# A change to a kernel

A Trainium2 kernel in raw Bass. Each change is traced through the code before it is run; then its result is given, and at the end why.

## The inputs

From the reference program:

~~~python
D_MODEL = 1024
BATCH = 1
SEQ = 256
DEPTH = 2
HEAD_DIM = 64
N_HEADS_A = D_MODEL // (2 * HEAD_DIM)
N_HEADS_B = D_MODEL // (2 * HEAD_DIM)
N_HEADS_C = D_MODEL // (2 * HEAD_DIM)
A_WIDTH = N_HEADS_A * HEAD_DIM
B_WIDTH = N_HEADS_B * HEAD_DIM
HYB_IN = 3 * A_WIDTH + 3 * B_WIDTH + N_HEADS_B
DIFF_QK = 2 * N_HEADS_C * HEAD_DIM
DIFF_V = N_HEADS_C * 2 * HEAD_DIM
D_FF = 2816
CONV_WIDTH = 3
ROPE_THETA = 10000.0
DILATED_PATTERNS = ((128, 1), (512, 4), (2048, 16))
BLOCK_Q = 128
NORM_EPS = 1e-6
SUBLN_EPS = 1e-5
N_EVEN = (DEPTH + 1) // 2
N_ODD = DEPTH // 2
CHUNK = 64
Q_BLOCK = 128
EPS = 1e-6
A_HEADS = 8
A_NOPE = 64
A_ROPE = 32
A_VDIM = 64
A_QLORA = 256
A_KVLORA = 128
B_HEADS = 4
B_DIM = 64
POOL_WINDOWS = (2, 4, 8, 16)
POOL_CH = 64
A_WIDTH_2 = A_HEADS * A_VDIM
B_WIDTH_2 = B_HEADS * B_DIM
C_WIDTH = len(POOL_WINDOWS) * POOL_CH
D_MIX = A_WIDTH_2 + B_WIDTH_2 + C_WIDTH
A_IN = A_QLORA + A_KVLORA + A_ROPE
B_IN = 3 * B_WIDTH_2
D_IN = A_IN + B_IN + C_WIDTH
def setup_inputs(seed=0):
    out = dict(first_inputs(seed))
    for name, value in second_inputs(seed + 1).items():
        if name != "x":
            out[name + "_2"] = value
    return out
def setup_inputs(seed=0):
    import zlib
    import numpy as np
    out = dict(_drawn_inputs(seed))
    spreads = {}
    factors = {'q_norm_g_2': 5.3,
     'kv_norm_g_2': 3.049,
     'final_g_2': 21.821,
     'pool_scale_2': 2.824,
     'b_group_2': 15.222}
    for name, (base, spread) in spreads.items():
        noise = np.random.default_rng([zlib.crc32(name.encode()), seed]).standard_normal(out[name].shape)
        drawn = base * np.exp(spread * noise) if base else spread * noise
        out[name] = __import__('jax').numpy.asarray(drawn.astype(out[name].dtype))
    for name, factor in factors.items():
        out[name] = (out[name] * factor).astype(out[name].dtype)
    return out
~~~

## The kernel

This version passes the check below. Parts that the changes do not touch are left out, as marked.

~~~python
import math
import numpy as np
import concourse.bass as bass
from concourse import mybir
from contextlib import ExitStack
F32 = mybir.dt.float32
F32R = mybir.dt.float32r
ALU = mybir.AluOpType
ACT = mybir.ActivationFunctionType
AX = mybir.AxisListType
P = 128
S = 256
NT = S // P
D = 1024
KT = D // P
HD = 64
DFF = 2816
FT = DFF // P
NFB = FT // 2
NE = 32
# ... lines 21 to 23 left out
LAYERS = 2
CH = 2048
RING = 3
AHEAD = 2
NEG = -1e30
EPS = 1e-6
# ... lines 30 to 36 left out
C_HYB_OUT = C_HYB + 12
C_FFN = [C_HYB_OUT + 4, 0]
C_DIFF = C_FFN[0] + 3 * NFB
C_DIFF_OUT = C_DIFF + 12
C_FFN[1] = C_DIFF_OUT + 4
C_LAYER = [C_FFN[1] + 3 * NFB, 0]
# ... lines 43 to 47 left out
S_LAYER = [C_LAYER[0], C_LAYER[0] + C_MOE]
# ... lines 49 to 52 left out
NPAIR = NE // 2
# ... lines 54 to 80 left out
    at, out = 0, {}
# ... lines 82 to 104 left out
T_L0, T_L0O, T_F0, T_L1, T_L1O, T_F1 = range(6)
def t_layer(l, j):
    return 6 + 4 * l + j
def build(nc, x, stream, router, small, const, fgain, out):
    es = ExitStack()
    with es:
        def sb(name, shape, dt=F32):
            return es.enter_context(nc.sbuf_tensor(name, shape, dt))
        def sem(name):
            return es.enter_context(nc.semaphore(name))
# ... lines 115 to 120 left out
        tok = sb("tok", [P, NT, D])
        xh_at = -(-nc.sbuf_base // 32) * 32
        xh = sb("x_high", [P, KT, S], F32R)
        xl = sb("x_low", [P, KT, S], F32R)
# ... lines 125 to 134 left out
        qk_tok = sb("qk_tok", [P, NT, 512])
        rope_a_at = -(-nc.sbuf_base // 32) * 32
        rope_a = sb("rope_a", [P, NT, 512])
        rope_b_at = -(-nc.sbuf_base // 32) * 32
        rope_b = sb("rope_b", [P, NT, 512])
# ... lines 140 to 161 left out
        fg = sb("final_gain", [P, D])
        ssq = sb("ssq", [P, NT, 2])
        rstd = sb("rstd", [P, NT])
        msq = sb("msq", [P, 16])
        cssq = sb("c_ssq", [P, 4])
        crs = sb("c_rstd", [P, 4])
# ... lines 168 to 173 stand in the diff
        f_w = [s[:, i * S:(i + 1) * S] for s, i in ((spare_c, 1), (spare_c, 2), (spare_s, 0), (spare_s, 1),
                                                    (spare_c, 0), (spare_s, 2))]
        rope_flat, stick_flat = (a[:, :, :].rearrange("p t d -> p (t d)") for a in (rope_a, sT))
# ... lines 177 to 184 left out
        def over(name, shape, dt, at):
            return nc.alloc_sbuf_tensor_at(name, shape, dt, offset=at)
        half_at = [[(ring_at if i < 9 else ch_at - 9 * 4 * CH) + (2 * i + half) * 2 * CH for half in range(2)] for i in range(12)]
        half_at += [[tok_at, tok_at + 2 * CH], [probs_at + 4 * CH, qk_tok_at], [fg_at, rope_a_at]]
        half_at += [[rope_b_at, probs_at + 2 * CH], [xh_at + 4 * CH, xh_at + 6 * CH]]
        in_one = [half_at[i][1] == half_at[i][0] + 2 * CH for i in range(SLOTS)]
        whole = {i: over(f"expert_part{i}", [P, CH], F32, half_at[i][0]) for i in range(SLOTS) if in_one[i]}
# ... lines 192 to 198 stand in the diff
        pos, share_over = kept[:, 0:NT * LANES], kept[:, NT * LANES:]
        xg = [over(f"slots_x{i}", [P, KT, 4 * CAP], F32, xh_at + i * 4 * KT * 4 * CAP) for i in range(2)]
        pick = over("pick", [P, 2, NT, 4 * CAP], F32R, probs_at)
        spread = over("spread", [P, 3, NT, P], F32R, sm_at)
# ... lines 203 to 209 left out
        router_wh, router_wl = (sb(f"router_{n}", [P, KT * (NG + NE)], F32R) for n in ("high", "low"))
# ... lines 211 to 213 left out
        B = [es.enter_context(nc.psum_tensor(f"bank{i}", [P, 512], F32)) for i in range(8)]
        x_in = [sem(f"x_in{t}") for t in range(NT)]
        head_in, const_in, small_in, fg_in, out_done = map(sem, (
            "const_head_in", "const_in", "small_in", "fg_in", "out_done"))
        half_in = [[sem(f"chunk_in{i}_{part}") for part in range(2)] for i in range(RING)]
        w_high, w_low, chunk_used = map(sem, ("w_high_ready", "w_low_ready", "chunk_used"))
        ssq_ready, rstd_ready, tok_ready = map(sem, ("ssq_ready", "rstd_ready", "tok_ready"))
        pool_step = sem("pool_step")
        t_done, t_high, t_low = map(sem, ("t_done", "t_high_ready", "t_low_ready"))
        h_ready, bank_done = sem("h_ready"), sem("bank_done")
        dve_step, act_step = sem("dve_step"), sem("act_step")
        qk_tok_ready, qk_tr, qkT_ready, v_ready = map(sem, ("qk_tok_ready", "qk_transposed", "qkT_ready", "v_ready"))
        rows_done, fmask_ready = sem("forget_rows_done"), sem("forget_mask_ready")
        f_z, f_neg, f_ln, negc_ready = map(sem, ("forget_z_ready", "forget_neg_ready", "forget_ln_ready", "neg_c_ready"))
        s_done, nm_ready, p_ready, p_tr, pT_ready, pv_done, o_done = map(sem, (
            "scores_done", "neg_max_ready", "probs_ready", "probs_transposed", "probsT_ready", "pv_done", "o_done"))
        hss_ready, hrs_ready, lam_sum, lam_exp = map(sem, ("head_ssq_ready", "head_rstd_ready", "lam_sum", "lam_exp"))
        conv_init, conv_ready, silu_ready, hid_ready, g_high, g_low = map(sem, (
            "conv_init", "conv_ready", "silu_ready", "hid_ready", "hid_high_ready", "hid_low_ready"))
# ... lines 233 to 238 stand in the diff
        lanes_ready, place_done, pick_ready, turner_ready, spread_done, spread_ready, comb_ready, route_ready = map(sem, (
            "lanes_ready", "places_done", "pick_ready", "turner_ready", "spread_done", "spread_ready", "combine_ready",
            "route_ready"))
        tok_high_ready, tok_low_ready, gx_done, x_even, x_odd = map(sem, (
            "tok_high_ready", "tok_low_ready", "slots_gathered", "slots_even_ready", "slots_odd_ready"))
        ys_half_done, ys_high_ready, ys_ready, sc_done = map(sem, (
            "result_half_done", "result_high_ready", "result_ready", "scatter_done"))
        over_turn = [sem(f"overflow_turn{l}") for l in range(LAYERS)]
        over_in = [sem(f"overflow_chunk_in{l}") for l in range(LAYERS)]
        c_ssq_ready, c_rstd_ready, c_tok_ready, mla_group, mla_q_copied = map(sem, (
            "c_ssq_ready", "c_rstd_ready", "c_tok_ready", "mla_group_done", "mla_q_copied"))
        z_done, na_ready, nexp_ready, ln_ready, sp_ready, cum_done, d_ready, a_ready, spv_done = map(sem, (
            "stick_z_done", "stick_na_ready", "stick_exp_ready", "stick_ln_ready", "stick_sp_ready", "stick_cum_done",
            "stick_d_ready", "stick_a_ready", "stick_pv_done"))
        pool_d, pool_dT, pool_y = map(sem, ("pool_d_done", "pool_dT_ready", "pool_y_done"))
        router_in, router_high, router_low = map(sem, ("router_in", "router_high_ready", "router_low_ready"))
        r_products = sem("router_products_done")
        r_biased, r_done, r_sub, r_exp, r_dif, r_exp2 = map(sem, (
            "router_biased", "router_done", "router_sub_ready", "router_exp_ready", "router_dif_ready", "router_exp2_ready"))
        block = es.enter_context(nc.Block())
        def cs(name, a=0, b=None):
            lo, hi = CONST[name]
            return con[:, lo + a:hi if b is None else lo + b]
        def ps(name, a=0, b=None):
            lo, hi = SMALL[name]
            return sml[:, lo + a:hi if b is None else lo + b]
        ident = cs("ident")
        @block.sync
        def _(sync):
# ... lines 268 to 289 left out
            def load_part(l, i):
# ... lines 291 to 316 left out
                for half in range(2):
                    lo = half * CH // 2
                    sync.dma_start(slot[at][half], stream[c][:, lo:lo + CH // 2]).then_inc(slot_in[at][half], 16)
            sync.wait_ge(w_low, 2)
            for l in range(LAYERS):
# ... lines 322 to 327 stand in the diff
                for i in FIRST_LOADS:
# ... lines 329 to 332 left out
        def _(pool):
            step = [0]
            def link(ins):
                step[0] += 1
                ins.then_inc(pool_step, 1)
# ... lines 338 to 343 stand in the diff
                for t in range(NT):
                    pool.wait_ge(ssq_ready, 4 * norm[0] - 3 + order.index((t, 1)))
                    link(nc.gpsimd.tensor_scalar(msq[:, t:t + 1], ssq[:, t, 0:1], ssq[:, t, 1:2], EPS, ALU.add, ALU.add))
                    nc.gpsimd.tensor_tensor(rstd[:, t:t + 1], msq[:, t:t + 1], cs("minus_half", 0, 1), ALU.pow)\
                        .then_inc(rstd_ready, 1)
# ... lines 349 to 352 left out
            for j in range(8):
# ... lines 354 to 356 left out
                nc.gpsimd.tensor_tensor(hrs[:, cols], msq[:, cols], cs("minus_half", 0, 2), ALU.pow).then_inc(hrs_ready, 1)
                if j < 7:
                    pool.wait_ge(hrs_ready, j + 1)
                    o = tok[:, :, j * P:(j + 1) * P]
                    nc.gpsimd.tensor_tensor(o, o, hrs[:, cols].unsqueeze(2).broadcast_to([P, NT, P]), ALU.mult)\
# ... lines 362 to 375 stand in the diff
                with pool.If(pool.value_load(route_i[0:1, 0:1], min_val=0, max_val=1)):
                    for e in range(NE):
                        pool.wait_ge(over_turn[l], 3 + 12 * e if e else 1)
                        for j, c in enumerate((expert_up(l, e), expert_up(l, e) + 1, expert_down(l, e))):
                            pool.dma_start(over_chunk[j][:, :], stream[c]).then_inc(over_in[l], 16)
            rms()
        @block.scalar
        def _(act):
            step = [0]
            norm = [0]
            def link(ins):
                step[0] += 1
                ins.then_inc(act_step, 1)
                act.wait_ge(act_step, step[0])
            def split(c, off=0):
                u = c % RING
                if S_LAYER[1] <= c < S_LAYER[1] + RING:
                    act.wait_ge(part_used, last_part(RING + u) + 1)
                if c >= RING or not isinstance(off, int):
                    act.wait_ge(chunk_used, off * RING + (c - RING + 1))
                n = WIDTH.get(c, CH) // 2
                for half in range(2):
# ... lines 398 to 405 stand in the diff
                        act.wait_ge(x_in[t], 16)
                    cols = slice(half * 512, half * 512 + 512)
                    nc.scalar.activation(tok[:, t, cols], h[:, t, cols], ACT.Square, scale=float(D) ** -0.5,
                                         accum_out=ssq[:, t, half:half + 1]).then_inc(ssq_ready, 1)
            def high(q, dst, gain, free):
                act.wait_ge(chunk_used, free) if free else None
                for k in range(T_TILES[q]):
                    b, at = t_place(k)
                    act.wait_ge(t_done, T_BANK_BASE[q] + b + 1)
                    if at:
                        act.wait_ge(t_low, T_BASE[q] + k - 1)
                    nc.scalar.activation(dst[:, k, :], B[4 + b][:, at * S:at * S + S], ACT.Copy, scale=gain(k)).then_inc(t_high, 1)
            def one(k):
                return cs("ones", 0, 1)
            def qkT_copy(n, dst, tile, rows=P):
                for t in range(NT):
                    act.wait_ge(qk_tr, 2 * n + t + 1)
# ... lines 423 to 432 stand in the diff
                        act.wait_ge(p_tr, first + a - 1)
# ... lines 434 to 441 left out
            def head_squares(a):
                if a % 2 and a >= 3:
                    j = (a - 3) // 2
                    act.wait_ge(o_done, 16 + 2 * j + 2)
                    for t in range(NT):
                        ins = nc.scalar.activation(gate[:, t, j % 2 * P:(j % 2 + 1) * P],
# ... lines 448 to 454 stand in the diff
                    if 1 <= g <= 4:
                        n = qk_first + g - 1
                        qkT_copy(n, (qT, kT)[(g - 1) % 2], 4 * ((g - 1) // 2))
                    if g == 5:
# ... lines 459 to 465 stand in the diff
            def glu(l):
                c0 = C_FFN[l]
                nc_b, nc_w = SMALL["conv_b"][0] + l * FT, SMALL["conv_w"][0] + l * 3 * FT
                def tile(f, fi, u, c, off, lookahead):
                    act.wait_ge(chunk_used, off * RING + (c + 1))
# ... lines 471 to 474 left out
                    nc.scalar.activation(conv[:, u, :], B[4 + u][:, 0:S], ACT.Identity, bias=bcol,
                                         scale=wcol).then_inc(conv_init, 1)
# ... lines 477 to 480 left out
                def high_part(fi, u, buf, free):
# ... lines 482 to 484 left out
                    nc.scalar.activation(gh[:, buf, u, :], hid[:, u, :], ACT.Copy).then_inc(g_high, 1)
# ... lines 486 to 503 left out
            def moe(l):
# ... lines 505 to 512 left out
                def spread_copy(q):
                    act.wait_ge(spread_done, q0 + q + 1)
                    turned = B[1 if q else 2][:, 0:NT * (P + 2 * NE)].rearrange("p (t n) -> p t n", t=NT)
                    nc.scalar.activation(spread[:, q % 3, :, :], turned[:, :, 0:P], ACT.Copy).then_inc(spread_ready, 1)
# ... lines 517 to 521 left out
                for p in range(NPAIR):
# ... lines 523 to 527 left out
                    if p % 2 and q + 1 < NQUAD:
                        spread_copy(q + 1)
# ... lines 530 to 535 stand in the diff
                        if half == 0:
                            act.wait_ge(ys_half_done, q0 + q + 1)
# ... lines 538 to 543 left out
                with act.If(overflow):
                    turn_is = over_turn[l]
                    act.wait_ge(turn_is, 2)
                    for k in range(KT):
                        ins = nc.scalar.activation(xg[0][:, k, :], B[k // 2][:, (k % 2) * S:(k % 2 + 1) * S], ACT.Copy,
                                                   scale=ps("norm2_g", l * KT + k, l * KT + k + 1))
                    ins.then_inc(turn_is, 1)
                    with act.Fori(0, NE) as e:
                        for t in range(NT):
                            act.wait_ge(turn_is, e * 12 + (4 + 6 * t))
                            nc.scalar.activation(m_gate[:, :], B[0][:, 0:DE], ACT.Silu).then_inc(turn_is, 1)
                            act.wait_ge(turn_is, e * 12 + (7 + 6 * t))
                            nc.scalar.activation(hidT[:, :, :], B[1][:, 0:2 * P].rearrange("p (k s) -> p k s", k=2), ACT.Copy)\
# ... lines 557 to 563 stand in the diff
            act.wait_ge(small_in, 16)
            high(T_L0, xh, lambda k: ps("attn_g", k, k + 1), 0)
            split(1)
            split(AHEAD)
# ... lines 568 to 575 left out
            high(T_L0O, xh, one, C_HYB_OUT)
            plain(C_HYB_OUT, 3)
            rms(1, True)
# ... lines 579 to 589 stand in the diff
            plain(C_DIFF_OUT, 3)
            rms(3, True)
# ... lines 592 to 603 stand in the diff
                        ins = nc.scalar.activation(c_tok[:, t, a:b], B[t][:, a:b], ACT.Square,
                                                   accum_out=cssq[:, 2 * t + j:2 * t + j + 1])
                ins.then_inc(c_ssq_ready, 1)
                plain(c0 + 2, 2)
                high(t_layer(l, 1), ch, lambda k: ps("c_g", l * 3 + k, l * 3 + k + 1), c0)
# ... lines 609 to 615 stand in the diff
                        nc.scalar.activation(x[:, i, :], x[:, i, :], function, **kw).then_inc(done, 1)
                def mla_plain(i, at, with_v):
# ... lines 618 to 620 left out
                    for t in range(NT):
                        src = B[first + t][:, 0:512 if with_v else 384].rearrange("p (a d) -> p a d", a=4)
                        if with_v:
                            nc.scalar.activation(v[:, t, 256 * (i % 2):256 * (i % 2) + 256].rearrange("p (a d) -> p a d", a=4),
                                                 src[:, :, HD:2 * HD], ACT.Copy).then_inc(v_ready, 1)
                        nc.scalar.activation(mla_tok[i % 2][:, t, :].rearrange("p (a d) -> p a d", a=4)[:, :, 0:HD],
                                             src[:, :, 0:HD], ACT.Copy).then_inc(mla_q_copied, 1)
# ... lines 628 to 654 left out
                nc.scalar.activation(router_wh[:, :], router_raw, ACT.Copy).then_inc(router_high, 1)
# ... lines 656 to 658 left out
                for t in range(NT):
                    nc.scalar.activation(tok_high[:, t, :], tok[:, t, :], ACT.Copy).then_inc(tok_high_ready, 1)
# ... lines 661 to 665 left out
        def _(dve):
            step = [0]
            tt, ts, stt = nc.vector.tensor_tensor, nc.vector.tensor_scalar, nc.vector.scalar_tensor_tensor
            def link(ins):
# ... lines 670 to 681 stand in the diff
            def plain(c0, n):
                for c in range(c0, c0 + n):
                    split(c + AHEAD)
            def normed(n):
                dve.wait_ge(rstd_ready, 2 * n + 1)
                ts(tok[:, 0, :], h[:, 0, :], rstd[:, 0:1], None, ALU.mult).then_inc(tok_ready, 1)
                dve.wait_ge(rstd_ready, 2 * n + 2)
                for half in range(2):
                    cols = slice(half * 512, half * 512 + 512)
                    ts(tok[:, 1, cols], h[:, 1, cols], rstd[:, 1:2], None, ALU.mult).then_inc(tok_ready, 1)
            def low(q, dst, hi, gain):
                for k in range(T_TILES[q]):
                    b, at = t_place(k)
                    dve.wait_ge(t_high, T_BASE[q] + k + 1)
                    stt(dst[:, k, :], B[4 + b][:, at * S:at * S + S], gain(k), hi[:, k, :].bitcast(F32),
# ... lines 697 to 722 stand in the diff
                    dve.wait_ge(s_done, first + a + 1)
                    if a >= 2:
                        dve.wait_ge(p_ready, first + a - 1)
                    for t, lo, hi in ((0, 0, 128), (1, 128, 384)):
                        nc.vector.tensor_tensor_reduce(
                            sm[:, a % 2, lo:hi], B[score_bank + a % score_banks][:, lo:hi], masks(a)[:, lo:hi], -scale, 3e38,
                            ALU.add, ALU.min, nmax[:, a, t:t + 1]).then_inc(nm_ready, 1)
                def probs(a):
# ... lines 731 to 736 left out
                    if diff and a % 2:
                        dve.wait_ge(dve_step, step[0])
                        step[0] += 1
                        ts(rden[:, a, :], rden[:, a, :], lamb[:, 6:7], None, ALU.mult).then_inc(dve_step, 1)
# ... lines 741 to 798 left out
            def glu(l):
# ... lines 800 to 819 left out
                with dve.Fori(0, (NFB - 1) // 2) as i:
                    for j in range(2):
                        c = c0 + 2 + 3 * j
                        split(c + AHEAD, i * 2)
                        split(c + 1 + AHEAD, i * 2)
# ... lines 825 to 831 stand in the diff
            def route(l):
                A3 = lambda j, n: rw[:, j, 0:NT * n].rearrange("p (t e) -> p t e", t=NT)
# ... lines 834 to 845 left out
                def token_low(t):
                    dve.wait_ge(tok_high_ready, NT * l + t + 1)
                    tt(tok_low[:, t, :], tok[:, t, :], tok_high[:, t, :].bitcast(F32), ALU.subtract).then_inc(tok_low_ready, 1)
# ... lines 849 to 852 left out
                ts(rT, B[0][0:n, 0:S], bias, None, ALU.add).then_inc(r_biased, 1)
# ... lines 854 to 892 left out
                parts = [turner[:, :, P:].rearrange("p t (e x) -> p t e x", x=2)[:, :, :, x] for x in range(2)]
# ... lines 894 to 902 left out
            def moe(l):
# ... lines 904 to 909 left out
                def combined(q):
                    dve.wait_ge(spread_ready, q0 + q + 1)
                    turned = B[1 if q else 2][:, 0:NT * (P + 2 * NE)].rearrange("p (t n) -> p t n", t=NT)
                    for half in range(2):
                        rows, at = slice(half * CAP, (half + 1) * CAP), P + 2 * (4 * q + 2 * half)
                        parts = turned[rows, :, at:at + 4].rearrange("p t (i x) -> p i t x", i=2)
                        ins = nc.vector.tensor_reduce(comb[rows, 2 * q:2 * q + 2], parts, AX.XY, ALU.add)
                    ins.then_inc(comb_ready, 1)
                def add():
# ... lines 919 to 935 left out
                for p in range(NPAIR):
                    q, g = p // 2, p // 4
# ... lines 938 to 943 stand in the diff
                        slots_odd(g + 1, p % 4, B[1])
                    for half in range(2 * (p % 2)):
# ... lines 946 to 951 stand in the diff
                dve.wait_ge(route_ready, l + 1)
# ... lines 953 to 968 left out
                nc.vector.engine_nop().then_inc(h_ready, 4)
            def gained(n, ready):
                dve.wait_ge(fg_in, 16 * ready)
                for t in range(NT):
                    dve.wait_ge(rstd_ready, 2 * n + t + 1)
                    stt(h[:, t, :], h[:, t, :], rstd[:, t:t + 1], fg[:, :], ALU.mult, ALU.mult).then_inc(h_ready, 2)
# ... lines 975 to 988 left out
            ts(gain_sub[:, :], ps("subln"), 1.0 - LAM_INIT, None, ALU.mult).then_inc(lam_sum, 1)
            dve.wait_ge(const_in, 16)
            dve.wait_ge(f_z, 1)
            stt(f_w[1], f_w[0], -1.0, f_w[0], ALU.mult, ALU.min).then_inc(f_neg, 1)
# ... lines 993 to 999 left out
            def forget_masks(first):
                for i in range(first, first + 4):
# ... lines 1002 to 1005 left out
                    tt(forget_mask[i][:, P:384], rows, cs("causal", P, 384), ALU.add).then_inc(fmask_ready, 1)
            def projections(c0, qk_first, kinds, start, between=None):
                for g in range(6):
                    c = c0 + 2 * g
                    split(c + AHEAD)
                    if g == 5:
                        start()
                    split(c + 1 + AHEAD)
                    if between is not None and g in (2, 3):
                        between(4 * (g - 2))
                    if g < 4:
                        kinds(g, qk_first + g, c + 1, 2 * (g % 2))
            def kinds0(g, n, c, banks):
                if g < 2:
                    rope(n, c, banks, *(("cos_q", "sin_q"), ("cos_k", "sin_k"))[g])
# ... lines 1021 to 1027 stand in the diff
            dve.wait_ge(fmask_ready, 8)
            rest()
            nc.vector.engine_nop().then_inc(tok_ready, 2)
            low(T_L0O, xl, xh, one)
            out_projection(C_HYB_OUT)
            normed(1)
# ... lines 1034 to 1041 stand in the diff
            start, rest = attention(16, 16, lambda a: cs("causal"), 1.0, P, True, None, 0, 6, 4)
            projections(C_DIFF, 4, kinds1, start)
            rest()
            last_head_norm()
            low(T_L1O, xl, xh, lambda k: gain_sub[:, 0:1])
            out_projection(C_DIFF_OUT)
            normed(3)
# ... lines 1049 to 1075 stand in the diff
                        dve.wait_ge(z_done, 4 * l + i + 1)
                        link(tt(zm[:, i, :], B[4 + i % 2][:, 0:384], cs("strict"), ALU.add))
                        stt(sw[:, i, :], zm[:, i, :], -1.0, zm[:, i, :], ALU.mult, ALU.min).then_inc(na_ready, 1)
                def mla_rotated(i):
                    first = MLA_BANKS[i]
                    for t in range(NT):
                        dve.wait_ge(mla_q_copied, 8 * l + 2 * i + t + 1)
                        src = B[first + t][:, 0:384].rearrange("p (a d) -> p a d", a=4)
                        a = rope_a[:, t, 0:128].rearrange("p (a d) -> p a d", a=4)
                        b = rope_b[:, t, 0:128].rearrange("p (a d) -> p a d", a=4)
                        co = cs("cos_m", 32 * t, 32 * t + 32).unsqueeze(1).broadcast_to([P, 4, 32])
                        si = cs("sin_m", 32 * t, 32 * t + 32).unsqueeze(1).broadcast_to([P, 4, 32])
# ... lines 1088 to 1108 left out
                for i in range(4):
                    dve.wait_ge(ln_ready, 4 * l + i + 1)
                    stt(sw[:, i, :], zm[:, i, :], 0.0, sw[:, i, :], ALU.max, ALU.add).then_inc(sp_ready, 1)
                mla_shared(0)
# ... lines 1113 to 1118 stand in the diff
                        scale = ps("pool_scale", l * 256, l * 256 + 256).unsqueeze(1).broadcast_to([P, NT, 256])
                        tt(tok[:, :, 768:1024], B[6][:, :].rearrange("p (t d) -> p t d", t=NT), scale, ALU.mult)
                        dve.wait_ge(spv_done, l + 1)
                        nc.vector.tensor_copy(tok[:, :, 512:768], B[7][:, :].rearrange("p (t d) -> p t d", t=NT))
# ... lines 1123 to 1125 left out
                nc.vector.engine_nop().then_inc(tok_ready, 2)
# ... lines 1127 to 1137 left out
        def _(pe):
# ... lines 1139 to 1143 left out
            def low_half(c, half, off=0):
                pe.wait_ge(w_low, off * (2 * RING) + (2 * c + half + 1))
# ... lines 1146 to 1163 left out
            def narrow(high, low, width, o, q):
                for k in range(KT):
                    lo = k * width
                    pe.wait_ge(t_low, T_BASE[q] + k + 1)
                    ins = product(o[0:width, 0:S], high[:, lo:lo + width], low[:, lo:lo + width], xh[:, k, :], xl[:, k, :],
                                  k == 0, k == KT - 1)
                return ins
# ... lines 1171 to 1188 stand in the diff
                pe.wait_ge(tok_ready if sem is None else sem, need)
# ... lines 1190 to 1216 left out
            def projections(c0, n0, q, start, between=None):
                for g in range(6):
                    if g == 1:
                        pe.wait_ge(f_z, 1)
                    if g in (2, 3):
                        pe.wait_ge(qk_tok_ready, 2 * (n0 + g - 2) + 2)
                    if g in (4, 5):
                        pe.wait_ge(qk_tok_ready, 2 * (n0 + g - 2) + 2)
                    b = 2 * (g % 2)
                    for j in group(c0 + 2 * g, 2, [B[b][:, :], B[b + 1][:, :]], 512, q if g == 0 else None):
                        if j == 0 and 1 <= g <= 4:
                            qk_transposes(n0 + g - 1)
                        if j == 0 and g in (2, 3) and between is not None:
                            between(4 * (g - 2))
                        if j == 0 and g == 5:
                            pe.wait_ge(qkT_ready, 2 * (n0 + 4))
                            pe.wait_ge(v_ready, n0 + 2)
                            start()
# ... lines 1235 to 1499 left out
            toks = [0]
# ... lines 1501 to 1511 left out
            pe.wait_ge(v_ready, 4)
            rest()
            pe.wait_ge(const_in, 16)
            transposes(T_L0O, tok, tokens_ready())
# ... lines 1516 to 1522 stand in the diff
            rest()
            transposes(T_L1O, tok, tokens_ready())
            out_projection(C_DIFF_OUT, T_L1O)
            normed_transposes(T_F1)
            glu(1)
            for l in range(LAYERS):
# ... lines 1529 to 1535 stand in the diff
                for j in group(c0 + 4, 2, [B[0][:, :], B[1][:, :]], G2W):
                    if j == 0:
                        transposes(t_layer(l, 1), c_tok, 2 * l + 2, 3, c_tok_ready)
# ... lines 1539 to 1650 left out
def _constants():
# ... lines 1652 to 1674 left out
    cos, sin = np.cos(ang).astype(f), np.sin(ang).astype(f)
    cos, sin = np.concatenate([cos, cos], 1), np.concatenate([-sin, sin], 1)
# ... lines 1677 to 1682 left out
    cos, sin = np.cos(ang).astype(f), np.sin(ang).astype(f)
# ... lines 1684 to 1700 left out
def _stream(a):
# ... lines 1702 to 1707 left out
    def columns(c, w, groups):
# ... lines 1709 to 1713 left out
    halves = [(0, 512), (512, 1024)]
# ... lines 1715 to 1731 left out
        c0 = C_LAYER[l]
# ... lines 1733 to 1747 left out
def _small(a):
# ... lines 1749 to 1752 left out
    def columns(w):
# ... lines 1754 to 1785 left out
~~~

## The check

Each version is built for the chip and then run in the instruction-level simulator with its race detector on. The run must end, and the outputs must be finite and agree with the reference within bounds. A version can fail by a data race, a semaphore race, a deadlock, NaN or inf, wrong values, a read of memory that it has not written, or a refusal by the build. The simulator fills memory that was never written with NaN and refuses most reads of bytes that still belong to an earlier tile.

## Change 1, to the kernel above

~~~diff
--- before.py
+++ after.py
@@ -168,6 +168,9 @@
         hss = sb("head_ssq", [P, 16])
         hrs = sb("head_rstd", [P, 16])
         gain_sub = sb("gain_sub", [P, 1])
+        fg_col = sb("final_gain_columns", [P, KT])
+        first_gain = sb("first_mixer_gain", [P, KT])
+        srs, eps_ms = sb("mixer_rstd", [P, NT]), sb("eps_mean_square", [P, 8])
         lamb = sb("lam", [P, 8])
         lamw = rope_a[:, 0, 0:HD]
         spare_c, spare_s = (a[0:8, :, :].rearrange("p t d -> p (t d)") for a in (c_tok, sm))
@@ -192,7 +195,7 @@
         slot = [[whole[i][:, half * CH // 2:(half + 1) * CH // 2] for half in range(2)] if in_one[i] else
                 [over(f"expert_part{i}_{half}", [P, CH // 2], F32, half_at[i][half])[:, :] for half in range(2)]
                 for i in range(SLOTS)]
-        over_chunk = [over(f"overflow_chunk{j}", [P, CH], F32, half_at[RING + j][0]) for j in range(3)]
+        over_chunk = [over(f"overflow_chunk{j}", [P, CH], F32, half_at[3 * RING + j][0]) for j in range(3)]
         tok_high = over("tok_high", [P, NT, D], F32R, v_at)
         tok_low = over("tok_low", [P, NT, D], F32R, gh_at)
         kept = over("routing_kept", [P, NT * (LANES + NE)], F32, c_tok_at + 4 * (2 * P + NT * (P + 2 * NE)))
@@ -233,6 +236,7 @@
         m_silu, m_hid, m_tr, m_turned = map(sem, (
             "expert_silu_ready", "expert_hid_ready", "expert_hid_transposed", "expert_hid_turned"))
         zero_ready = sem("zero_ready")
+        fg_col_in, gain_ready = sem("final_gain_columns_in"), sem("first_mixer_gain_ready")
         head_normed = sem("heads_normed")
         slot_in = [[sem(f"expert_part_in{i}_{half}") for half in range(2)] for i in range(SLOTS)]
         part_used = sem("expert_part_used")
@@ -322,6 +326,9 @@
                 last = S_LAYER[l] + C_MOE - 1
                 for c in range(S_LAYER[l] if l else RING, last):
                     load(c)
+                    if c == C_FFN[0]:
+                        columns = fgain[0][0:1, :].rearrange("o (k p) -> p (o k)", p=P)
+                        sync.dma_start(fg_col[:, :], columns, allow_slow_non_contiguous=True).then_inc(fg_col_in, 16)
                 for i in HOISTED:
                     load_part(l, i)
                 load(last)
@@ -338,6 +345,18 @@
                 pool.wait_ge(pool_step, step[0])
             pool.wait_ge(head_in, 16)
             norm = [0]
+            def mixer_rms(l):
+                norm[0] += 1
+                for t in range(NT):
+                    pool.wait_ge(ssq_ready, 4 * norm[0] - 2 + 2 * t)
+                    eps = EPS if l else eps_ms[:, t:t + 1]
+                    link(nc.gpsimd.tensor_scalar(msq[:, t:t + 1], ssq[:, t, 0:1], ssq[:, t, 1:2], eps, ALU.add, ALU.add))
+                    nc.gpsimd.tensor_tensor(srs[:, t:t + 1], msq[:, t:t + 1], cs("minus_half", 0, 1), ALU.pow)\
+                        .then_inc(rstd_ready, 1)
+                    for j in range(2):
+                        ins = nc.gpsimd.tensor_scalar(eps_ms[:, 4 + 2 * t + j:5 + 2 * t + j], msq[:, t:t + 1], EPS, 0.0,
+                                                      ALU.mult, ALU.add)
+                link(ins)
             def rms(by_half=False):
                 order = HALVES[by_half]
                 norm[0] += 1
@@ -362,14 +381,15 @@
                         .then_inc(head_normed, 1)
             rms(True)
             rms()
+            link(nc.gpsimd.tensor_scalar(eps_ms[:, 0:NT], msq[:, 0:NT], EPS, 0.0, ALU.mult, ALU.add))
             for l in range(LAYERS):
                 if l:
                     pool.wait_ge(part_used, last_part(14) + 1)
                 pool.dma_start(router_raw, router[l]).then_inc(router_in, 16)
-                rms()
+                mixer_rms(l)
                 pool.wait_ge(c_ssq_ready, l + 1)
                 link(nc.gpsimd.tensor_tensor(msq[:, 0:4], cssq[:, :], cs("inv_c"), ALU.mult))
-                link(nc.gpsimd.tensor_scalar(msq[:, 4:8], msq[:, 0:4], 1.0, EPS, ALU.mult, ALU.add))
+                link(nc.gpsimd.tensor_tensor(msq[:, 4:8], msq[:, 0:4], eps_ms[:, 4:8], ALU.add))
                 nc.gpsimd.tensor_tensor(crs[:, :], msq[:, 4:8], cs("minus_half", 0, 4), ALU.pow).then_inc(c_rstd_ready, 1)
                 rms(True)
                 pool.wait_ge(route_ready, l + 1)
@@ -398,8 +418,10 @@
                     cols = slice(half * n, half * n + n)
                     act.wait_ge(half_in[u][half], (off + c // RING) * 16 + 16)
                     nc.scalar.activation(wh[:, u, cols], raw[:, u, cols], ACT.Copy).then_inc(w_high, 1)
-            def rms(additions, by_half=False):
+            def rms(additions, by_half=False, pieces=range(4)):
                 for i, (t, half) in enumerate(HALVES[by_half]):
+                    if i not in pieces:
+                        continue
                     if additions:
                         act.wait_ge(h_ready, 4 * (additions - 1) + i + 1)
                     elif half == 0:
@@ -423,10 +445,13 @@
                     nc.scalar.activation(dst[0:rows, tile:tile + 4, t * P:(t + 1) * P],
                                          B[6 + t][0:rows, :].rearrange("p (a s) -> p a s", a=4), ACT.Copy)\
                         .then_inc(qkT_ready, 1)
-            def copy_v(c, banks, at, src=None):
+            def copy_v(c, banks, at, scale=None, norm=0):
                 act.wait_ge(chunk_used, c + 1)
+                if scale is not None:
+                    act.wait_ge(rstd_ready, 2 * norm + 2)
                 for t in range(NT):
-                    nc.scalar.activation(v[:, t, at:at + 512], B[banks + t][:, :], ACT.Copy).then_inc(v_ready, 1)
+                    nc.scalar.activation(v[:, t, at:at + 512], B[banks + t][:, :], ACT.Copy,
+                                         scale=1.0 if scale is None else scale[:, t:t + 1]).then_inc(v_ready, 1)
             def softmaxes(first, heads, between=None):
                 for a in heads:
                     if a >= 2:
@@ -448,7 +473,7 @@
                                                    tok[:, t, j * P:(j + 1) * P], ACT.Square,
                                                    accum_out=hss[:, 2 * j + t:2 * j + t + 1])
                     ins.then_inc(hss_ready, 1)
-            def projections(c0, qk_first, first):
+            def projections(c0, qk_first, first, scale=None, norm=0):
                 for g in range(6):
                     c = c0 + 2 * g
                     split(c + AHEAD)
@@ -459,7 +484,7 @@
                         softmaxes(first, (0, 1))
                     split(c + 1 + AHEAD)
                     if g >= 4:
-                        copy_v(c + 1, 2 * (g % 2), 512 * (g - 4))
+                        copy_v(c + 1, 2 * (g % 2), 512 * (g - 4), scale, norm)
             def plain(c0, n):
                 for c in range(c0, c0 + n):
                     split(c + AHEAD)
@@ -530,6 +555,8 @@
                     act.wait_ge(m_tr, p0 + p + 1)
                     nc.scalar.activation(hidT[:, :, :], B[0][:, 0:2 * P].rearrange("p (k s) -> p k s", k=2), ACT.Copy)\
                         .then_inc(m_turned, 1)
+                    if p == NPAIR - 1 and l + 1 < LAYERS:
+                        split(S_LAYER[l + 1])
                     if g + 1 < NG and p % 2 == 0:
                         slots_even(g + 1, p % 4, B[1])
                     for half in range(2 * (p % 2)):
@@ -557,7 +584,6 @@
                                 .then_inc(turn_is, 1)
                     act.wait_ge(turn_is, 3 + 12 * NE)
                 if l + 1 < LAYERS:
-                    split(S_LAYER[l + 1])
                     split(S_LAYER[l + 1] + 1)
             rms(0)
             split(C_FB)
@@ -579,11 +605,12 @@
             high(T_F0, xh, lambda k: ps("ffn_g", k, k + 1), C_FFN[0])
             split(C_FFN[0] - 1 + AHEAD)
             glu(0)
-            rms(2)
+            rms(2, False, range(2))
             high(T_L1, xh, lambda k: ps("attn_g", KT + k, KT + k + 1), C_DIFF)
+            rms(2, False, range(2, 4))
             act.wait_ge(lam_sum, 1)
             nc.scalar.activation(lamb[:, 2:4], lamb[:, 0:2], ACT.Exp).then_inc(lam_exp, 1)
-            projections(C_DIFF, 4, 16)
+            projections(C_DIFF, 4, 16, rstd, 2)
             softmaxes(16, range(2, 16), head_squares)
             head_squares(17)
             high(T_L1O, xh, lambda k: gain_sub[:, 0:1], C_DIFF_OUT)
@@ -592,12 +619,20 @@
             high(T_F1, xh, lambda k: ps("ffn_g", KT + k, KT + k + 1), C_FFN[1])
             split(C_FFN[1] - 1 + AHEAD)
             glu(1)
-            rms(4)
+            act.wait_ge(gain_ready, 1)
             for l in range(LAYERS):
                 c0 = S_LAYER[l]
-                rms(5 + 2 * l)
-                high(t_layer(l, 0), xh, lambda k: ps("norm1_g", l * KT + k, l * KT + k + 1), c0)
-                plain(c0, 2)
+                if l == 0:
+                    rms(4, False, range(2))
+                    high(t_layer(0, 0), xh, lambda k: first_gain[:, k:k + 1], c0)
+                    rms(4, False, range(2, 4))
+                    plain(c0, 1)
+                    rms(5)
+                    plain(c0 + 1, 1)
+                else:
+                    high(t_layer(l, 0), xh, lambda k: ps("norm1_g", l * KT + k, l * KT + k + 1), c0)
+                    rms(7)
+                    plain(c0, 2)
                 act.wait_ge(chunk_used, c0 + 2)
                 for t in range(NT):
                     for j, (a, b) in enumerate(((0, 256), (256, 384))):
@@ -609,7 +644,7 @@
                 n = 8 + 5 * l
                 qkT_copy(n, sT, 0)
                 plain(c0 + 4, 2)
-                copy_v(c0 + 5, 0, 512)
+                copy_v(c0 + 5, 0, 512, srs, 5 + 2 * l)
                 def stick(function, first, n, ready, done, x, **kw):
                     for i in range(first, first + n):
                         act.wait_ge(ready, 4 * l + i + 1)
@@ -670,12 +705,12 @@
                 step[0] += 1
                 ins.then_inc(dve_step, 1)
                 dve.wait_ge(dve_step, step[0])
-            def split(c, off=0):
+            def split(c, off=0, halves=range(2)):
                 u = c % RING
                 if S_LAYER[1] <= c < S_LAYER[1] + RING:
                     dve.wait_ge(part_used, last_part(2 * RING + u) + 1)
                 n = WIDTH.get(c, CH) // 2
-                for half in range(2):
+                for half in halves:
                     cols = slice(half * n, half * n + n)
                     dve.wait_ge(w_high, off * (2 * RING) + (2 * c + half + 1))
                     tt(wl[:, u, cols], raw[:, u, cols], wh[:, u, cols].bitcast(F32), ALU.subtract).then_inc(w_low, 1)
@@ -697,26 +732,36 @@
                         ALU.mult, ALU.subtract).then_inc(t_low, 1)
             def one(k):
                 return cs("ones", 0, 1)
-            def rope(n, c, banks, cos, sin):
+            def scaled_by(o, src, scale, table):
+                if scale is None:
+                    return tt(o, src, table, ALU.mult)
+                return stt(o, src, scale, table, ALU.mult, ALU.mult)
+            def rope(n, c, banks, cos, sin, scales=None, norm=0):
                 dve.wait_ge(chunk_used, c + 1)
+                if scales is not None:
+                    dve.wait_ge(rstd_ready, 2 * norm + 2)
                 for t in range(NT):
                     src = B[banks + t][:, :].rearrange("p (a d) -> p a d", a=8)
                     co = cs(cos, t * HD, (t + 1) * HD).unsqueeze(1).broadcast_to([P, 8, HD])
                     si = cs(sin, t * HD, (t + 1) * HD).unsqueeze(1).broadcast_to([P, 8, HD])
                     a = rope_a[:, t, :].rearrange("p (a d) -> p a d", a=8)
                     b = rope_b[:, t, :].rearrange("p (a d) -> p a d", a=8)
-                    tt(a, src, co, ALU.mult)
-                    tt(b[:, :, 0:32], src[:, :, 32:64], si[:, :, 0:32], ALU.mult)
-                    link(tt(b[:, :, 32:64], src[:, :, 0:32], si[:, :, 32:64], ALU.mult))
+                    by = None if scales is None else scales[:, t:t + 1]
+                    scaled_by(a, src, by, co)
+                    scaled_by(b[:, :, 0:32], src[:, :, 32:64], by, si[:, :, 0:32])
+                    link(scaled_by(b[:, :, 32:64], src[:, :, 0:32], by, si[:, :, 32:64]))
                     if n:
                         dve.wait_ge(qk_tr, 2 * (n - 1) + t + 1)
                     tt(qk_tok[:, t, :], rope_a[:, t, :], rope_b[:, t, :], ALU.add).then_inc(qk_tok_ready, 1)
-            def scaled(n, c, banks, parts):
+            def scaled(n, c, banks, parts, scales=None):
                 dve.wait_ge(chunk_used, c + 1)
                 for t in range(NT):
                     dve.wait_ge(qk_tr, 2 * (n - 1) + t + 1)
                     for a, b, f in parts:
-                        ins = ts(qk_tok[:, t, a:b], B[banks + t][:, a:b], f, None, ALU.mult)
+                        if scales is None:
+                            ins = ts(qk_tok[:, t, a:b], B[banks + t][:, a:b], f, None, ALU.mult)
+                        else:
+                            ins = ts(qk_tok[:, t, a:b], B[banks + t][:, a:b], scales[:, t:t + 1], f, ALU.mult, ALU.mult)
                     ins.then_inc(qk_tok_ready, 1)
             def attention(first, n, masks, scale, dv, diff, between=None, score_bank=0, turned_bank=6, score_banks=2):
                 def scores(a):
@@ -825,7 +870,6 @@
                         for u in range(2):
                             tile(i * 4 + (2 + 2 * j + u), i * 4 + (f0 + 2 + 2 * j + u), u, (1 + j) % 2)
                         split(c + 2 + AHEAD, i * 2)
-                plain(c0 + 3 * NFB - 1, 1)
                 c = c0 + 3 * NFB - 1
                 for t, half in ((0, 0), (0, 1), (1, 0), (1, 1)):
                     add_bank(t, half, c if t and half else None)
@@ -938,6 +982,8 @@
                     dve.wait_ge(m_silu, p0 + p + 1)
                     dve.wait_ge(comb_ready, q0 + q + 1)
                     stt(m_hidden[:, :], m_gate[:, :], comb[:, p:p + 1], B[0][:, DE:2 * DE], ALU.mult, ALU.mult).then_inc(m_hid, 1)
+                    if p == NPAIR - 1 and l + 1 < LAYERS:
+                        split(S_LAYER[l + 1], 0, (0,))
                     if p % 2 and q + 1 < NQUAD:
                         combined(q + 1)
                     if g + 1 < NG and p % 2:
@@ -946,6 +992,8 @@
                         dve.wait_ge(ys_high_ready, 2 * (q0 + q) + half + 1)
                         cols = slice(half * 512, (half + 1) * 512)
                         tt(ys_low[:, cols], B[2 + half][:, :], ys_high[:, cols].bitcast(F32), ALU.subtract).then_inc(ys_ready, 1)
+                        if p == NPAIR - 1 and half == 0 and l + 1 < LAYERS:
+                            split(S_LAYER[l + 1], 0, (1,))
                     if p % 4 == 2 and g + 2 < NG:
                         picks(g + 2)
                 add()
@@ -1021,7 +1069,7 @@
                 else:
                     scaled(n, c, banks, [(0, 512, HD ** -0.5 if g == 2 else 1.0)])
             def kinds1(g, n, c, banks):
-                rope(n, c, banks, *(("cos_q", "sin_q"), ("cos_k", "sin_k"))[g % 2])
+                rope(n, c, banks, *(("cos_q", "sin_q"), ("cos_k", "sin_k"))[g % 2], rstd, 2)
             start, rest = attention(0, 16, lambda a: cs("dilated") if a < 8 else forget_mask[a - 8], 1.0, HD, False,
                                     None, 0, 6, 4)
             projections(C_HYB, 0, kinds0, start, forget_masks)
@@ -1034,8 +1082,10 @@
             low(T_F0, xl, xh, lambda k: ps("ffn_g", k, k + 1))
             split(C_FFN[0] - 1 + AHEAD)
             glu(0)
-            normed(2)
             low(T_L1, xl, xh, lambda k: ps("attn_g", KT + k, KT + k + 1))
+            split(C_DIFF + 1)
+            dve.wait_ge(fg_col_in, 16)
+            tt(first_gain[:, :], fg_col[:, :], ps("norm1_g", 0, KT), ALU.mult).then_inc(gain_ready, 1)
             dve.wait_ge(lam_exp, 1)
             link(tt(lamb[:, 5:6], lamb[:, 3:4], lamb[:, 2:3], ALU.subtract))
             link(ts(lamb[:, 6:7], lamb[:, 5:6], -LAM_INIT, None, ALU.add))
@@ -1049,27 +1099,35 @@
             low(T_F1, xl, xh, lambda k: ps("ffn_g", KT + k, KT + k + 1))
             split(C_FFN[1] - 1 + AHEAD)
             glu(1)
-            gained(4, 1)
             for l in range(LAYERS):
                 c0 = S_LAYER[l]
                 n = 8 + 5 * l
                 if l:
-                    split(c0)
-                normed(5 + 2 * l)
-                if l:
+                    low(t_layer(l, 0), xl, xh, lambda k: ps("norm1_g", l * KT + k, l * KT + k + 1))
                     split(c0 + 1)
-                low(t_layer(l, 0), xl, xh, lambda k: ps("norm1_g", l * KT + k, l * KT + k + 1))
-                plain(c0, 4)
+                    plain(c0, 4)
+                else:
+                    dve.wait_ge(gain_ready, 1)
+                    low(t_layer(0, 0), xl, xh, lambda k: first_gain[:, k:k + 1])
+                    split(c0 + 1)
+                    plain(c0, 1)
+                    dve.wait_ge(fg_in, 16)
+                    dve.wait_ge(ssq_ready, 20)
+                    for t in range(NT):
+                        tt(h[:, t, :], h[:, t, :], fg[:, :], ALU.mult).then_inc(h_ready, 2)
+                    plain(c0 + 1, 3)
+                dve.wait_ge(rstd_ready, 2 * (5 + 2 * l) + 2)
                 dve.wait_ge(c_rstd_ready, l + 1)
                 for t in range(NT):
                     ts(c_tok[:, t, 0:256], B[t][:, 0:256], crs[:, 2 * t:2 * t + 1], None, ALU.mult)
                     ts(c_tok[:, t, 256:384], B[t][:, 256:384], crs[:, 2 * t + 1:2 * t + 2], None, ALU.mult)
                     kr = B[t][:, 384:416]
-                    tt(rope_a[:, t, 0:32], kr, cs("cos_m", 32 * t, 32 * t + 32), ALU.mult)
-                    tt(rope_b[:, t, 0:16], kr[:, 16:32], cs("sin_m", 32 * t, 32 * t + 16), ALU.mult)
-                    link(tt(rope_b[:, t, 16:32], kr[:, 0:16], cs("sin_m", 32 * t + 16, 32 * t + 32), ALU.mult))
+                    by = srs[:, t:t + 1]
+                    scaled_by(rope_a[:, t, 0:32], kr, by, cs("cos_m", 32 * t, 32 * t + 32))
+                    scaled_by(rope_b[:, t, 0:16], kr[:, 16:32], by, cs("sin_m", 32 * t, 32 * t + 16))
+                    link(scaled_by(rope_b[:, t, 16:32], kr[:, 0:16], by, cs("sin_m", 32 * t + 16, 32 * t + 32)))
                     tt(kr_tok[:, t, :], rope_a[:, t, 0:32], rope_b[:, t, 0:32], ALU.add).then_inc(c_tok_ready, 1)
-                scaled(n, c0 + 3, 2, [(0, 256, HD ** -0.5), (256, 512, 1.0)])
+                scaled(n, c0 + 3, 2, [(0, 256, HD ** -0.5), (256, 512, 1.0)], srs)
                 low(t_layer(l, 1), cl, ch, lambda k: ps("c_g", l * 3 + k, l * 3 + k + 1))
                 def stick_masked(first):
                     for i in range(first, first + 2):
@@ -1113,6 +1171,10 @@
                 stick_minus(0)
                 mla_shared(1)
                 stick_minus(2)
+                if l == 0:
+                    dve.wait_ge(ssq_ready, 24)
+                    for t in range(NT):
+                        ts(h[:, t, :], h[:, t, :], rstd[:, t:t + 1], None, ALU.mult)
                 def other_outputs(a):
                     if a == 6:
                         dve.wait_ge(pool_y, l + 1)
@@ -1171,18 +1233,25 @@
             def run(steps):
                 for _ in steps:
                     pass
-            def normed_transposes(q):
+            def normed_transposes(q, additions=None):
                 n = toks[0]
-                toks[0] += 3
-                pe.wait_ge(tok_ready, n + 1)
+                src = tok
+                if additions is None:
+                    toks[0] += 3
+                    pe.wait_ge(tok_ready, n + 1)
+                else:
+                    src = h
                 for t in range(NT):
                     for b in range(4):
-                        if t and b % 2 == 0:
+                        if additions is not None:
+                            if b % 2 == 0:
+                                pe.wait_ge(h_ready, 4 * (additions - 1) + 2 * t + b // 2 + 1)
+                        elif t and b % 2 == 0:
                             pe.wait_ge(tok_ready, n + 2 + b // 2)
                         first = 4 * (b // 2) + b % 2
                         for k in (first, first + 2):
                             at = t_place(k)[1] * S + t * P
-                            ins = nc.tensor.transpose(B[4 + b][:, at:at + P], tok[:, t, k * P:(k + 1) * P], ident)
+                            ins = nc.tensor.transpose(B[4 + b][:, at:at + P], src[:, t, k * P:(k + 1) * P], ident)
                         if t:
                             ins.then_inc(t_done, 1)
             def transposes(q, src, need, nk=KT, sem=None):
@@ -1516,7 +1585,7 @@
             out_projection(C_HYB_OUT, T_L0O)
             normed_transposes(T_F0)
             glu(0)
-            normed_transposes(T_L1)
+            normed_transposes(T_L1, 2)
             start, rest = attention(16, 16, head_rows, lambda a, t: v[:, t, (a // 2) * P:(a // 2 + 1) * P], P, True, by_pair=True)
             projections(C_DIFF, 4, T_L1, start)
             pe.wait_ge(v_ready, 8)
@@ -1529,7 +1598,7 @@
                 c0 = S_LAYER[l]
                 n = 8 + 5 * l
                 vr = 8 + 6 * l
-                normed_transposes(t_layer(l, 0))
+                normed_transposes(t_layer(l, 0), 7 if l else 4)
                 run(group(c0, 2, [B[0][:, 0:G0W], B[1][:, 0:G0W]], G0W, t_layer(l, 0)))
                 run(group(c0 + 2, 2, [B[2][:, :], B[3][:, :]], G1W))
                 pe.wait_ge(c_tok_ready, 2 * l + 2)
~~~

### Trace

1. Hunks in order.
- New SBUF tensors `fg_col`, `first_gain`, `srs`, `eps_ms`.
- `over_chunk` moves from slots 3..5 to slots 9..11.
- New semaphores `fg_col_in`, `gain_ready`.
- Sync: strided DMA of `fgain[0]` into `fg_col`.
- Pool: `mixer_rms` reads `ssq` and writes `msq`, `srs`, `eps_ms[:, 4:8]`; `eps_ms[:, 0:2]` is written after norm 4; the `crs` epsilon comes from `eps_ms`.
- ACT: `rms` gains `pieces`; `copy_v` scales by `rstd` or `srs`; `split(S_LAYER[1])` moves into the last expert pair; `rms(2)`, `rms(4)`, `rms(5)`, `rms(7)` move around `high`.
- DVE: `split` by halves; `rope` and `scaled` take a per-token scale; the last `plain` of `glu` goes.
- DVE: `normed(2)`, `gained(4, 1)`, `normed(5 + 2 * l)` go; `h *= fg` and later `h *= rstd` are added.
- PE: `normed_transposes` reads `h` directly, gated by `h_ready`, for additions 2, 4 and 7.

2. Counts. Norm n raises `ssq_ready` to 4n+1..4n+4 and `rstd_ready` to 2n+1, 2n+2. `mixer_rms(0)` has `norm[0]` = 6 and waits 22 and 24, the second piece of each token tile of norm 5. `mixer_rms(1)` has `norm[0]` = 8 and waits 30 and 32. `h_ready`: addition 4 gives 13..16, the new `tt(h, h, fg).then_inc(h_ready, 2)` gives 18 and 20, and `rms(5)` waits 17..20. PE waits `4 * (additions - 1) + 2 * t + b // 2 + 1`: 5..8, 13..16, 25..28, and b // 2 selects k in 0..3 or 4..7, the matching column half. `tok_ready` loses three groups of 3 on DVE, and PE skips `toks[0] += 3` in those three calls. All counts agree.

3. Waits that left with `gained(4, 1)`. It held `dve.wait_ge(rstd_ready, 2 * n + t + 1)`, 9 for t = 0 and 10 for t = 1, before raising `h_ready` to 18 and 20. Pool raises `rstd_ready` 9 and 10 after the linked `tensor_scalar(msq[:, t:t + 1], ssq[:, t, 0:1], ssq[:, t, 1:2], ...)`. So ACT's `rms(5)`, which writes `accum_out=ssq[:, t, half:half + 1]`, used to come after Pool's norm 4 read of the same words.

4. Does anything still order that read before that write? ACT runs `rms(4, False, range(2, 4))`, `plain(c0, 1)`, `rms(5)`.
- `split(c0 + 2)` waits on `chunk_used` (PE) and `half_in` (sync DMA).
- `rms(5)` waits on `h_ready` 17..20, raised by DVE.
- Before raising it, DVE waits on `gain_ready`, `t_high`, `w_high`, `fg_in` and `ssq_ready` 20. None of these is raised by Pool.
- `dve.wait_ge(rstd_ready, 2 * (5 + 2 * l) + 2)` stands after `plain(c0 + 1, 3)`, later than the two multiplies.
- The last earlier DVE wait on `rstd_ready` is `normed(3)` at 7 and 8, which covers norm 3 only.

`ssq_ready` 20 says that ACT finished norm 4's squares, not that Pool consumed them. Pool and DVE are released by the same increments: Pool reads `ssq[:, 0]` after 18 and `ssq[:, 1]` after 20, while the DVE to ACT chain rewrites `ssq[:, 0, 0]` onward. The Trainium skill, "Trainium Architecture — The Big Picture", states that engines synchronize only through semaphores. The waits inside sync's `load(c)` are left out; the loaded chunk c0 + 2 has no printed link to Pool. On the printed lines, Pool's read of `ssq` for norm 4 and ACT's write for norm 5 are unordered: a write-after-read race in SBUF.

5. The other norms, same question. `rms(2)` follows `h_ready` 5, behind `normed(1)` with its `rstd_ready` waits. `rms(3)` follows the new wait for 6 in `rope`, made at g = 0 of layer 1. `rms(4)` follows `normed(3)`. `rms(6)` follows the wait for 12. `rms(7)` follows the expert block, behind the norm 6 wait in omitted lines. Only the step from 4 to 5 lost its link.

6. `h` accesses. PE reads `h` in the transposes; `low` waits `t_high` for every k, each behind `t_done`, so `h *= fg` follows the PE reads. `ssq_ready` 20 covers ACT's norm 4 reads of `h`. `h *= rstd` waits `ssq_ready` 24 for norm 5's reads, and `rstd` still holds norm 4 because `mixer_rms` writes `srs`; the wait for 12 covers its write. Several `link` calls lie between the two updates of `h`. The instructions between `h *= rstd` and the next addition are left out.

7. `tok` as the discarded output of Square. `rms(2)` pieces 2 and 3 now write `tok[:, 1]` later, and DVE's attention output follows the `rstd_ready` 6 wait. `rms(5)` and `rms(7)` precede the waits for 12 and 16. Each later DVE write of `tok` is gated.

8. New names and first reads. `fg_col` is read after `fg_col_in` 16. `first_gain` is read on ACT and DVE after `gain_ready` 1. `eps_ms[:, 0:2]` is linked before `mixer_rms(0)` reads it. `eps_ms[:, 4:8]` is written for both t and closed by `link(ins)`. `srs` is read after 12 or 16 on DVE and, through `2 * norm + 2`, on ACT. Nothing is read unwritten.

9. Moved splits. The removed `plain(c0 + 3 * NFB - 1, 1)` was `split(c0 + 3 * NFB + 1)`: chunk `C_DIFF + 1` after `glu(0)` and `S_LAYER[0] + 1` after `glu(1)`. Both reappear after `low`, so `w_low` rises in chunk order. For l = 0, ACT splits c0 + 2 before `rms(5)` and DVE's `plain(c0, 1)` needs only that, so no cycle forms. The early `split(S_LAYER[1])` keeps its `part_used` waits on both engines. With `RING` = 3, `over_chunk` starts at `ch_at - 36 * CH + 36 * CH` = `ch_at`, out of slots 3..5 that the `part_used` wait ties to `wh`. `last_part` and the load of that chunk are left out.

10. Operands. Each `stt` has one PSUM tensor input, an SBUF float32 pointer scalar and an SBUF table, all from partition 0; the Trainium skill, "PSUM — Partial Sum Buffer", allows one PSUM tensor input. Pool touches SBUF only, and its two pointer scalars share float32. `Copy` with a pointer scale has the form of `high`. SBUF growth is about 100 bytes per partition.

11. Values. With r = msq4^-0.5 and h' = h·fg, the product r·rstd5 equals (ms(h') + EPS·msq4)^-0.5, which is `srs` with `eps_ms[:, t]`. The projection input h·fg·norm1_g is `first_gain` applied to `h`. The compressed norms see inputs larger by 1/srs, and their epsilon EPS·msq = EPS/srs² matches. The residual becomes h·fg·r. The algebra holds.

12. Forecast. The fault met first is that of step 4: the missing order between Pool's read of `ssq` in norm 4 and ACT's `accum_out` write in `rms(5)` is absent on every schedule, even where Pool happens to finish in time. A stall or race around the early split of step 9 would come later and depends on omitted lines. The run is expected to fail with a data race on `ssq`.

Verdict before the run: it fails with a data race (chance of passing: 17 in 100).

### Result

The version failed with a data race.

~~~text
RaceCondition: Single-core race (core 0)
WRITE(ssq) without proper synchronization with prior op READ(ssq) which is Pool instruction #45, but this WRITE is only synchronized with Pool instructions through #44.
Prior Instruction I-1080 :  PL TensorScalarPtr wait:S[ssq_ready]>=18 out=[dt.float32@msq_set:[[16, 128], [1, 1]]] in=[dt.float32@ssq_set:[[4, 128], [1, 1]], dt.float32@ssq_set+1:[[4, 128], [1, 1]], 0.000001] op0=AluOpType.add reverse0=False op1=AluOpType.add reverse1=False apply_transpose=False is_tensor_scalar_addr=False is_scalar_tensor_tensor=False is_tensor_tensor_scan=False negate_second_output=False  update:S[pool_step]++1
Current Instruction I-2466 : ACT Activation wait:S[h_ready]>=17 out=[dt.float32@tok_set:[[2048, 128], [1, 512]], dt.float32@ssq_set:[[4, 128], [1, 1]]] in=[dt.float32@residual_set:[[2048, 128], [1, 512]], 0, 0.03125, 0] func=ActivationFunctionType.Square  update:S[ssq_ready]++1
~~~

## Trying a fix

Step 4 found it. The READ is Pool #45, the norm 4 `tensor_scalar` for t = 0 released by `ssq_ready` >= 18; the WRITE is ACT's first `rms(5)` Square, released by `h_ready` >= 17. The repair must put `rstd_ready` 10 back ahead of DVE's `fg` multiplies.

~~~diff
--- before.py
+++ after.py
@@ -1114,4 +1114,5 @@
                     dve.wait_ge(fg_in, 16)
                     dve.wait_ge(ssq_ready, 20)
+                    dve.wait_ge(rstd_ready, 10)
                     for t in range(NT):
                         tt(h[:, t, :], h[:, t, :], fg[:, :], ALU.mult).then_inc(h_ready, 2)
~~~

Pool raises `rstd_ready` 10 only after both linked norm 4 reads of `ssq`, so `h_ready` 17 to 20, and the ACT writes behind them, follow those reads. Norm 4 needs `ssq_ready` 20, already awaited, so no cycle appears; increments 11 and 12 come only after `rms(5)`, hence after this wait. What remains is a second fault behind the first, around the early splits or `over_chunk`, where omitted lines decide. Chance of passing: 80 in 100.

The patched version passed the check.

The pass confirms that waiting for norm 4 on Pool orders its `ssq` reads before `rms(5)`; no fault showed behind the race, and the version was not run on a chip. The patch cures it. It gives up the overlap of DVE's `fg` multiplies, and of the splits queued behind them, with the end of norm 4. The same wait on ACT, just before `rms(5)`, would leave the multiplies free, so the wait did not have to stand ahead of them, as the try says it must. The `ssq_ready` 20 wait is now implied.

## Why change 1 failed

A write to a reused scratch tensor needs a chain of waits from the last read on another engine; the writer's own count proves no read. This follows from the Trainium skill, "Trainium Architecture — The Big Picture": engines synchronize only through semaphores. Before the change, the per-token `rstd_ready` waits inside `gained(4, 1)` protected these lines.

A chip is exposed as well: a late Pool read would take norm 5's sums and give a wrong `rstd` and `eps_ms` (not run).

The trace in hindsight. Steps 3 and 4 decided it, and they hold: the waits that left, and the search for another chain from Pool.

Step 4 rested on the left-out `load(c)`; the message shows that it carries no order with the Pool read. Step 5 (norm 6 wait), step 6 (lines after `h *= rstd`) and step 9 (`last_part`, the early split, `over_chunk`) also rested on left-out lines. The patched version keeps all of these unchanged and passes, so on what the check ran they give no stall, race or wrong value. The printed lines do not show whether the check's inputs enter the overflow branch that uses `over_chunk`.

To carry over. When a block is removed or moved, list its waits and check whether one of them was the only order between another engine's read of a reused scratch tensor such as `ssq` and its next write. A wait on the writer's own semaphore does not show that the reader has finished.
